# Sharing the low-part subtraction of the attention probabilities between VectorE and GpSimd in the forgetting-attention layer

A Trainium2 kernel in raw Bass, reviewed for correctness before it was run.

## The reference

~~~python
import math
import jax, jax.numpy as jnp
from jax import lax
import numpy as np
D_MODEL = 1024
BATCH = 1
SEQ = 1024
DEPTH = 2
CHUNK = 64
N_A = DEPTH // 2
N_B = DEPTH - N_A
HEAD_DIM = 64
H_A = D_MODEL // HEAD_DIM
D_ATT = H_A * HEAD_DIM
Q_BLOCK = 128
H_B = D_MODEL // HEAD_DIM
KV_B = 4
GROUP_B = H_B // KV_B
WINDOW = 128
N_WIN_CHUNKS = WINDOW // CHUNK
D_FF = 2816
CONV_W = 3
EPS = 1e-6
NEG = -1e30
kernel_name = "yoco_fox_swa_sink_convffn_adaln"
def _rmsnorm(x, g):
    xf = x.astype(jnp.float32)
    y = xf * lax.rsqrt(jnp.mean(xf * xf, axis=-1, keepdims=True) + EPS)
    return (y * g.astype(jnp.float32)).astype(x.dtype)
def _modulate(x, g, shift, scale):
    return _rmsnorm(x, g) * (1.0 + scale[:, None, :]) + shift[:, None, :]
def _alibi_slopes(n_heads):
    return jnp.exp2(-8.0 * (jnp.arange(n_heads, dtype=jnp.float32) + 1.0) / n_heads)
def _forgetting_attention(h, w_in, b_f, w_o):
    B, S, _ = h.shape
    proj = h @ w_in
    q = proj[..., :D_ATT].reshape(B, S, H_A, HEAD_DIM)
    k = proj[..., D_ATT:2 * D_ATT].reshape(B, S, H_A, HEAD_DIM)
    v = proj[..., 2 * D_ATT:3 * D_ATT].reshape(B, S, H_A, HEAD_DIM)
    logf = jax.nn.log_sigmoid((proj[..., 3 * D_ATT:] + b_f).astype(jnp.float32))
    F = jnp.cumsum(logf, axis=1)
    F_k = F.transpose(0, 2, 1)
    nb = S // Q_BLOCK
    qb = q.reshape(B, nb, Q_BLOCK, H_A, HEAD_DIM).transpose(1, 0, 2, 3, 4)
    Fb = F.reshape(B, nb, Q_BLOCK, H_A).transpose(1, 0, 3, 2)
    kpos = jnp.arange(S)
    scale = 1.0 / math.sqrt(HEAD_DIM)
    def block(args):
        qi, Fi, i = args
        s = jnp.einsum('bqhd,bkhd->bhqk', qi, k).astype(jnp.float32) * scale
        s = s + Fi[..., None] - F_k[:, :, None, :]
        qpos = i * Q_BLOCK + jnp.arange(Q_BLOCK)
        s = jnp.where(kpos[None, :] <= qpos[:, None], s, NEG)
        p = jax.nn.softmax(s, axis=-1).astype(v.dtype)
        return jnp.einsum('bhqk,bkhd->bqhd', p, v)
    o = lax.map(block, (qb, Fb, jnp.arange(nb)))
    o = o.transpose(1, 0, 2, 3, 4).reshape(B, S, D_ATT)
    return o @ w_o
def _band(t):
    B, S, G, Dh = t.shape
    nc = S // CHUNK
    prev = jnp.pad(t[:, :S - CHUNK], ((0, 0), (CHUNK, 0), (0, 0), (0, 0)))
    cur = t.reshape(B, nc, CHUNK, G, Dh)
    prev = prev.reshape(B, nc, CHUNK, G, Dh)
    return jnp.concatenate([prev, cur], axis=2)
def _shared_kv(x, c_act, g, ada_w, ada_b, w_kv):
    B, S, _ = x.shape
    mod = c_act @ ada_w + ada_b
    shift, scale = jnp.split(mod, 2, axis=-1)
    h = _modulate(x, g, shift, scale)
    kv = h @ w_kv
    k = kv[..., :KV_B * HEAD_DIM].reshape(B, S, KV_B, HEAD_DIM)
    v = kv[..., KV_B * HEAD_DIM:].reshape(B, S, KV_B, HEAD_DIM)
    return _band(k), _band(v)
def _swa_sinks(h, w_q, sinks, w_o, k_band, v_band):
    B, S, _ = h.shape
    nc = S // CHUNK
    q = (h @ w_q).reshape(B, nc, CHUNK, KV_B, GROUP_B, HEAD_DIM)
    s = jnp.einsum('bnqgrd,bnkgd->bngrqk', q, k_band).astype(jnp.float32) / math.sqrt(HEAD_DIM)
    qi = jnp.arange(CHUNK)
    kj = jnp.arange(N_WIN_CHUNKS * CHUNK)
    dist = jnp.abs(qi[:, None] + CHUNK - kj[None, :]).astype(jnp.float32)
    slopes = _alibi_slopes(H_B).reshape(KV_B, GROUP_B)
    s = s - slopes[None, None, :, :, None, None] * dist[None, None, None, None]
    valid = (jnp.arange(nc)[:, None] > 0) | (kj[None, :] >= CHUNK)
    s = jnp.where(valid[None, :, None, None, None, :], s, NEG)
    sink = sinks.astype(jnp.float32).reshape(KV_B, GROUP_B)[None, None, :, :, None, None]
    m = jnp.maximum(jnp.max(s, axis=-1, keepdims=True), sink)
    e = jnp.exp(s - m)
    denom = jnp.sum(e, axis=-1, keepdims=True) + jnp.exp(sink - m)
    p = (e / denom).astype(v_band.dtype)
    o = jnp.einsum('bngrqk,bnkgd->bnqgrd', p, v_band).reshape(B, S, H_B * HEAD_DIM)
    return o @ w_o
def _conv_ffn(h, w_up, conv_w, conv_b, w_down):
    S = h.shape[1]
    u = h @ w_up
    up = jnp.pad(u, ((0, 0), (CONV_W - 1, 0), (0, 0)))
    conv = conv_b + sum(conv_w[j] * up[:, j:j + S] for j in range(CONV_W))
    gate, val = jnp.split(conv, 2, axis=-1)
    return (jax.nn.silu(gate) * val) @ w_down
def setup_inputs(seed: int = 0) -> dict:
    key = jax.random.key(seed)
    ks = jax.random.split(key, 24)
    D = D_MODEL
    nrm = jax.random.normal
    f32 = jnp.float32
    return {
        "x": nrm(ks[0], (BATCH, SEQ, D), f32),
        "c": nrm(ks[1], (BATCH, D), f32),
        "ada_w": nrm(ks[2], (DEPTH, D, 6 * D), f32) * (0.5 * D ** -0.5),
        "ada_b": nrm(ks[3], (DEPTH, 6 * D), f32) * 0.02,
        "norm1_g": 1.0 + 0.02 * nrm(ks[4], (DEPTH, D), f32),
        "norm2_g": 1.0 + 0.02 * nrm(ks[5], (DEPTH, D), f32),
        "a_w_in": nrm(ks[6], (N_A, D, 3 * D_ATT + H_A), f32) * D ** -0.5,
        "a_b_f": 2.0 + 0.5 * nrm(ks[7], (N_A, H_A), f32),
        "a_w_o": nrm(ks[8], (N_A, D_ATT, D), f32) * D_ATT ** -0.5,
        "kv_ada_w": nrm(ks[9], (D, 2 * D), f32) * (0.5 * D ** -0.5),
        "kv_ada_b": nrm(ks[10], (2 * D,), f32) * 0.02,
        "kv_norm_g": 1.0 + 0.02 * nrm(ks[11], (D,), f32),
        "kv_w": nrm(ks[12], (D, 2 * KV_B * HEAD_DIM), f32) * D ** -0.5,
        "b_w_q": nrm(ks[13], (N_B, D, H_B * HEAD_DIM), f32) * D ** -0.5,
        "b_sinks": nrm(ks[14], (N_B, H_B), f32),
        "b_w_o": nrm(ks[15], (N_B, H_B * HEAD_DIM, D), f32) * (H_B * HEAD_DIM) ** -0.5,
        "ffn_w_up": nrm(ks[16], (DEPTH, D, 2 * D_FF), f32) * D ** -0.5,
        "ffn_conv_w": nrm(ks[17], (DEPTH, CONV_W, 2 * D_FF), f32) * CONV_W ** -0.5,
        "ffn_conv_b": nrm(ks[18], (DEPTH, 2 * D_FF), f32) * 0.02,
        "ffn_w_down": nrm(ks[19], (DEPTH, D_FF, D), f32) * D_FF ** -0.5,
        "final_g": 1.0 + 0.02 * nrm(ks[20], (D,), f32),
    }
def reference(x, c, ada_w, ada_b, norm1_g, norm2_g, a_w_in, a_b_f, a_w_o,
              kv_ada_w, kv_ada_b, kv_norm_g, kv_w, b_w_q, b_sinks, b_w_o,
              ffn_w_up, ffn_conv_w, ffn_conv_b, ffn_w_down, final_g):
    c_act = jax.nn.silu(c)
    k_band = v_band = None
    for l in range(DEPTH):
        mod = c_act @ ada_w[l] + ada_b[l]
        sh1, sc1, g1, sh2, sc2, g2 = jnp.split(mod, 6, axis=-1)
        if l == N_A:
            k_band, v_band = _shared_kv(x, c_act, kv_norm_g, kv_ada_w, kv_ada_b, kv_w)
        h = _modulate(x, norm1_g[l], sh1, sc1)
        if l < N_A:
            y = _forgetting_attention(h, a_w_in[l], a_b_f[l], a_w_o[l])
        else:
            j = l - N_A
            y = _swa_sinks(h, b_w_q[j], b_sinks[j], b_w_o[j], k_band, v_band)
        x = x + g1[:, None, :] * y
        h = _modulate(x, norm2_g[l], sh2, sc2)
        x = x + g2[:, None, :] * _conv_ffn(h, ffn_w_up[l], ffn_conv_w[l], ffn_conv_b[l], ffn_w_down[l])
    return _rmsnorm(x, final_g)
_drawn_inputs = setup_inputs
def setup_inputs(seed=0):
    import zlib
    import numpy as np
    out = dict(_drawn_inputs(seed))
    spreads = {}
    factors = {'norm1_g': 8.0,
     'norm2_g': 6.618,
     'kv_ada_b': 8.0,
     'kv_norm_g': 8.0,
     'b_sinks': 4.38,
     'ffn_conv_b': 7.198,
     'final_g': 2.937}
    for name, (base, spread) in spreads.items():
        noise = np.random.default_rng([zlib.crc32(name.encode()), seed]).standard_normal(out[name].shape)
        drawn = base * np.exp(spread * noise) if base else spread * noise
        out[name] = __import__('jax').numpy.asarray(drawn.astype(out[name].dtype))
    for name, factor in factors.items():
        out[name] = (out[name] * factor).astype(out[name].dtype)
    return out
~~~

## The kernel before

This version passed the check below.

Parts that the change does not touch are left out, as marked.

~~~python
from contextlib import ExitStack
import numpy as np
import concourse.bass as bass
from concourse import mybir
F32 = mybir.dt.float32
F32R = mybir.dt.float32r
ALU = mybir.AluOpType
ACT = mybir.ActivationFunctionType
P = 128
D = 1024
S = 1024
HALF = 512
KT = D // P
HD = 64
NH = D // HD
KV = 4
CH = 64
FF = 2816
FT = FF // P
NG = 4
EPS = 1e-6
NEG = -1e30
QSCALE = 1.0 / 8.0
W_ATT_A = 0
W_OUT_A = W_ATT_A + 6 * NG
W_FFN = [W_OUT_A + 8, 0]
W_KV = W_FFN[0] + 3 * FT
W_Q_B = W_KV + 4
W_OUT_B = W_Q_B + 8
W_FFN[1] = W_OUT_B + 8
W_TILES = W_FFN[1] + 3 * FT
RAW = 2
SPL = 3
M_SH1, M_SC1, M_G1, M_SH2, M_SC2, M_G2 = (8 * i for i in range(6))
M_L1 = 48
M_KV = 96
G_N1, G_N2, G_KV, G_FIN = 0, 16, 32, 40
TASKS = [(0, kb) for kb in range(4)] + [(1, kb) for kb in range(8)]
NT = len(TASKS)
LAG = 3
NP = 4
MAXIMA = [(i, 0) for i in range(8)] + [(i, 1) for i in range(4, 8)]
NM = len(MAXIMA)
MAX_V = [0, 0, 0, 3, 3, 3, 3, 0]
MAX_K = (1, 4, 7)
MAX_T = [2, 1, 1, 1, 1, 1, 1, 2, 2, 0, 0, 0]
V_EARLY = 3
V_TASK = 4 * NT - V_EARLY
PREFACE = 16
FILL = [2] * 16 + [1] * 24 + [2] * 4
FILL_FIRST = [1] * 40 + [2] * 4
PAIR_LOADS = {27: (0, 1, 2), 28: (3, 4), 30: (5,), 33: (6,)}
PAIR_SPLITS = {28: (0,), 29: (1,), 30: (2,), 31: (3,), 32: (4,), 33: (5,)}
OUT_BESIDE = {30: (0,), 31: (1,), 32: (2,), 33: (3,), 34: (4, 5)}
PAIRS_BEHIND = [6, 7]
OUT_BEHIND = [6]
LOAD_6 = 34
X_EARLY = {28: 0, 30: 1}
ADA_EARLY = 27
CB_EARLY = 34
ROWS_EARLY = (38, 40, 43, 45)
OUT_A_BESIDE = {25: (0,), 28: (1,), 31: (2,), 34: (3,), 37: (4,), 40: (5,), 44: (6,)}
PAIRS = FT
NORMAL = 2
PRODUCTS = [("A11", "B11", 3), ("A12", "B21", 0), ("S1", "T1", 1), ("S2", "T2", 3), ("S4", "B22", 1),
            ("A22", "T4", 2), ("S3", "T3", 3)]
T_AT = {"T1": 0, "T3": 1, "T2": 2, "T4": 3}
BLOCKS = 4 * NORMAL + 9 * (PAIRS - NORMAL) + 4
AHEAD = 2
G2_EARLY = 4
def ada_steps(p):
    if p in (2, 3):
        return 4 * (p - 2), 4, p - 2, p == 2
    if 4 <= p < 20:
# ... lines 75 to 94 left out
LAST = 6
SQ_0 = [0, 8, 18, 34, 44]
SS_0 = [0, 0, 7, 19, 26]
H_0 = [0, 8, 24, 40, 48]
T_0 = [0, 8, 24, 40, 40]
SUM_OUT, SUM_DOWN = 3, 2
SUM_NEXT = {1: 3, 2: 4, 3: 3}
def out_count(layer, m, h):
    return 10 * layer + (m + 1 if m < LAST else LAST + 2 * h + m - LAST + 1)
def maxima_at(counts, at):
    a = sum(counts[:at])
    return range(a, a + counts[at])
def task_span(t):
    c, kb = TASKS[t]
    lo = max(kb * P, c * HALF)
    return lo, (c + 1) * HALF - lo
def qk_part(n):
    return n % 2, n % 4 // 2
def qk_pos(n):
    pair = n // 4
    if pair == 0:
        return 2 + n % 2
    return 6 * (pair // 2) + 4 * (pair % 2) + n % 2
def qk_steps(g, T):
    fill, done = (FILL, 0) if g else (FILL_FIRST, PREFACE)
    if T >= len(fill):
        return []
    a = done + sum(fill[:T])
    steps = range(a, min(a + fill[T], 4 * KT) if g == NG - 1 else a + fill[T])
    return [(8 * g + 4 + i // KT, i % KT) for i in steps]
def qk_done(g, T):
    return [n for n, k in (qk_steps(g, T - 1) if T else []) if k == KT - 1]
def program(nc, x_t, c_row, ada_t, mod_b, gains, w_stream, w_f, b_f, sinks, conv, ident, mask,
            stair, alibi, out_t):
    ctx = ExitStack()
    with ctx:
        base = (nc.sbuf_base + 63) // 64 * 64
        K_ = 1024
        def at(name, shape, dt, kb):
            return nc.alloc_sbuf_tensor_at(name, shape, dt, offset=base + int(kb * K_))
        def sem(name):
            return ctx.enter_context(nc.semaphore(name))
        H = at("H", [P, KT, 2, S], F32R, 0)
        Hf = at("Hf", [P, KT, 2, S], F32, 0)
        ada_raw0 = at("ada_raw0", [P, KT, 2, D], F32, 0)
        cb0 = at("cb0", [P, D], F32, 160)
        X = at("X", [P, KT, S], F32, 64)
        w_raw = at("w_raw", [P, RAW, 1024], F32, 96)
        w_spl = at("w_spl", [P, SPL, 2, 1024], F32R, 104)
        QS = [at(f"QS{i}", [P, 2, S], F32R, kb) for i, kb in enumerate((64, 80))]
        QM = [at(f"QM{i}", [P, 2, S], F32R, kb) for i, kb in enumerate((72, 88))]
        KS = [at(f"KS{i}", [P, 2, S], F32R, kb) for i, kb in enumerate((128, 144))]
        KL = [at(f"KL{i}", [P, 2, S], F32R, kb) for i, kb in enumerate((136, 152))]
        V = at("V", [P, KT, 2, 6, HD], F32R, 160)
        negF = at("negF", [P, 2, S], F32, 184)
        PH = [at(f"PH{i}", [P, HALF], F32R, 192 + 2 * i) for i in range(NP)]
        PF = [at(f"PF{i}", [P, HALF], F32, 200 + 2 * i) for i in range(NP)]
        PL = [at(f"PL{i}", [P, HALF], F32R, 200 + 2 * i) for i in range(NP)]
# ... lines 153 to 173 left out
        Y = at("Y", [P, KT, S], F32, 0)
# ... lines 175 to 177 left out
        TB = at("TB", [P, 4, 2, 4, HALF], F32R, 128)
# ... lines 179 to 190 left out
        PAD = CH
        KSB = at("KSB", [P, KV, PAD + S], F32R, 128)
        KLB = at("KLB", [P, KV, PAD + S], F32R, 145)
        VB = at("VB", [P, 8, KV, 2, HD], F32R, 162)
        VBs = at("VBs", [P, 8, KV, 2, HD], F32R, 64)
        QB = at("QB", [P, 2, S // CH, 2, CH], F32R, 80)
        PB = [at(f"PB{i}", [P, 4, P], F32, kb) for i, kb in enumerate((178, 180, 196))]
        PTB = [at(f"PTB{i}", [P, 2, 512], F32R, kb) for i, kb in enumerate((182, 200))]
# ... lines 199 to 201 left out
        CB = 215.5
# ... lines 203 to 226 left out
        BK = [ctx.enter_context(nc.psum_tensor(f"bank{i}", [P, 4, HALF], F32)) for i in range(2)]
# ... lines 228 to 231 left out
        PV_BANK, PJ_BANK = 6, 7
        dO = nc.dram_tensor("scratch_o", [8, P, S], F32).ap()
        dX = nc.dram_tensor("scratch_x", [KT, P, S], F32).ap()
        dF = nc.dram_tensor("scratch_f", [16, S], F32).ap()
        dC = nc.dram_tensor("scratch_c", [1, D], F32).ap()
# ... lines 237 to 259 left out
        sum_ps = sem("sum_ps")
        rt_done = sem("rt_done")
        rs_done = sem("rs_done")
        t_done = sem("t_done")
        h_hi = sem("h_hi")
        h_lo = sem("h_lo")
        z_v = sem("z_v")
        z_a = sem("z_a")
        f_ps = sem("f_ps")
        f_out = sem("f_out")
        const_r = sem("const_r")
        nf_in = [sem(f"nf_in{i}") for i in range(2)]
        qk_ps = sem("qk_ps")
        qk_hi = sem("qk_hi")
        qk_lo = sem("qk_lo")
        v_ps = sem("v_ps")
        v_hi = sem("v_hi")
        v_lo = sem("v_lo")
        m_ps = sem("m_ps")
        s_read = sem("s_read")
        nm_done = sem("nm_done")
        mt_ps = sem("mt_ps")
        m_rows = sem("m_rows")
        s_ps = sem("s_ps")
        p_exp = sem("p_exp")
        p_hi = sem("p_hi")
        p_lo = sem("p_lo")
        pv_ps = sem("pv_ps")
        o_ln = sem("o_ln")
        o_rec = sem("o_rec")
        o_add = sem("o_add")
        o_out = [sem(f"o_out{i}") for i in range(2)]
        o_outB = [[sem(f"o_outB{i}{e}") for e in range(2)] for i in range(2)]
        o_in = [sem(f"o_in{k}") for k in range(KT)]
        o_hi = sem("o_hi")
        o_lo = sem("o_lo")
        wo_ps = sem("wo_ps")
        wo_ev = sem("wo_ev")
        up_ps = sem("up_ps")
        b_hi = sem("b_hi")
        b_ready = sem("b_ready")
        b_used = sem("b_used")
        s_sum = sem("s_sum")
        tt_f = sem("tt_f")
        tt_hi = sem("tt_hi")
        tt_lo = sem("tt_lo")
        u_copy = sem("u_copy")
        c_sum = sem("c_sum")
        adaf_in = [sem(f"adaf_in{i}") for i in range(2)]
        cv0 = sem("cv0")
        cv1 = sem("cv1")
        cv2 = sem("cv2")
        silu_done = sem("silu_done")
        prod = sem("prod")
        hid_hi = sem("hid_hi")
# ... lines 315 to 342 left out
        def ada_done(m):
            return ADA_1 + 3 * m + min(m, G2_EARLY)
        MODS = [(G_N1, M_SC1, M_SH1), (G_N2, M_SC2, M_SH2), (G_KV, M_KV + 8, M_KV),
                (G_N1 + 8, M_L1 + M_SC1, M_L1 + M_SH1), (G_N2 + 8, M_L1 + M_SC2, M_L1 + M_SH2)]
        def tile_order(pos):
            return pos - 3 * FT * sum(pos >= w0 + 3 * FT for w0 in W_FFN)
        def block_at(layer, b, part, lo=0, hi=HALF):
            u = (W_FFN[layer] + b // 2) % SPL
# ... lines 351 to 378 left out
        def _(sp):
# ... lines 380 to 398 left out
            for pos in range(3, W_TILES):
                if pos in (W_KV + 2, W_KV + 3):
                    store_x(pos - W_KV - 2)
                if pos == W_KV + 3:
                    sp.dma_start(bias_s[:], alibi).then_inc(bias_in, 16)
                if pos == W_OUT_A + 4:
                    for pr in range(KT - 2):
                        if pr == 0:
                            sp.wait_ge(qk_ps, 8 * NG)
                        for e in range(2):
                            sp.wait_ge(o_out[e], 16 * (pr + 1))
                        sp.dma_start(Hf[:, pr, 1], dO[pr]).then_inc(o_in[pr], 16)
                layer = sum(pos - RAW >= w0 for w0 in W_FFN) - 1
                if layer >= 0 and pos - RAW < W_FFN[layer] + 3 * FT:
                    sp.wait_ge(b_ready, BLOCKS * layer + last_block_of(pos - RAW - W_FFN[layer]) + 1)
# ... lines 414 to 422 left out
        def _(pool):
            def split(pos, u, raw_value, free):
# ... lines 425 to 436 left out
                for q in range(0, 1024, 256):
                    last = pool.tensor_tensor(w_spl[:, u % SPL, 1, q:q + 256], w_raw[:, u % RAW, q:q + 256],
                                              w_spl[:, u % SPL, 0, q:q + 256].bitcast(F32), ALU.subtract)
                last.then_inc(w_ready, 1)
            def split_vg(pos):
# ... lines 442 to 445 left out
                for k in range(4):
                    last = pool.tensor_tensor(lo[:, k], raw[:, k], hi[:, k].bitcast(F32), ALU.subtract)
                last.then_inc(w_ready, 1)
            pool.wait_ge(set_done, 1)
# ... lines 450 to 476 left out
            def ffn(layer):
                w0, n0 = W_FFN[layer], BLOCKS * layer
                def low(b, src):
                    pool.wait_ge(b_hi, n0 + b + 1)
                    for q in (0, 256):
                        last = pool.tensor_tensor(block_at(layer, b, 1, q, q + 256), src[:, q:q + 256],
                                                  block_at(layer, b, 0, q, q + 256).bitcast(F32), ALU.subtract)
                    last.then_inc(b_ready, 1)
                def blocks(dst, x, y, op):
# ... lines 486 to 500 left out
                                           ALU.mult).then_inc(b_hi, 1)
                        low(b, raw_at(layer, t, half))
                for p in range(NORMAL, PAIRS):
                    t, b, n = pair_tile(p), pair_block(p), 4 * strassen_count(layer, p)
                    a11, a12 = raw_at(layer, t, 0), raw_at(layer, t, 1)
                    a21, a22 = raw_at(layer, t + 1, 0), raw_at(layer, t + 1, 1)
                    low(b, a11)
                    low(b + 1, a12)
                    raw(t + 1)
                    blocks(S3f[:], a11, a21, ALU.subtract)
                    pool.wait_ge(s_sum, n + 1)
                    blocks(a21, a21, a22, ALU.add)
                    pool.wait_ge(s_sum, n + 2)
                    pool.wait_ge(b_ready, n0 + b + 2)
                    blocks(a11, a21, a11, ALU.subtract)
                    pool.wait_ge(s_sum, n + 3)
                    blocks(a12, a12, a11, ALU.subtract)
                    low(b + 2, a21)
                    low(b + 3, a11)
                    low(b + 4, a12)
                    low(b + 5, a22)
                    low(b + 6, S3f[:])
                    for s in range(2):
                        low(b + 7 + s, raw_at(layer, t + 2, s))
                for half in range(2):
                    for s in range(2):
                        low(BLOCKS - 4 + 2 * half + s, raw_at(layer, 3 * FT - 2 + half, s))
            for pos in range(6, W_OUT_A + 3):
                tile(pos)
            for pr in range(KT - 1):
                pool.wait_ge(o_in[pr], 16)
                for q in range(0, S, 256):
                    last = pool.tensor_scalar(H[:, pr, 0, q:q + 256], Hf[:, pr, 1, q:q + 256], 1.0, 1.0, ALU.mult, ALU.mult)
                last.then_inc(o_hi, 1)
                pool.wait_ge(o_hi, pr + 1)
                for q in range(0, S, 256):
                    last = pool.tensor_tensor(H[:, pr, 1, q:q + 256], Hf[:, pr, 1, q:q + 256],
                                              H[:, pr, 0, q:q + 256].bitcast(F32), ALU.subtract)
                last.then_inc(o_lo, 1)
            for pos in range(W_OUT_A + 3, W_FFN[0]):
                tile(pos)
            def add_squares(n, m, h):
                pool.wait_ge(sq_done, SQ_0[n] + 8 * h + m + 1)
                first = ss[:, half_of(h)]
                if m == 1:
                    first = sq_at(n, 0, h)
                else:
                    pool.wait_ge(ss_done, SS_0[n] + 6 * h + m - 1)
                for q in (0, 256):
                    last = pool.tensor_tensor(ss[:, h * HALF + q:h * HALF + q + 256], first[:, q:q + 256],
                                              sq_at(n, m, h)[:, q:q + 256], ALU.add)
                last.then_inc(ss_done, 1)
            ffn(0)
            tile(W_KV)
            for m in range(1, 7):
                add_squares(2, m, 0)
            for m in range(1, 4):
# ... lines 558 to 568 left out
        def _(pe):
# ... lines 570 to 662 left out
            def maximum(h, c):
# ... lines 664 to 679 left out
                k0 = half * HALF
                n = min(HALF, (i + 1) * P - k0)
                diagonal = half == i // 4
                last = pe.matmul(bank(c % 2, 0, n), QS[pp][:, e, i * P:i * P + P], KS[pp][:, e, k0:k0 + n],
# ... lines 684 to 691 left out
            def score(g, T):
                h, t = 4 * g + T // NT, T % NT
                pp, e, n_task = h // 2 % 2, h % 2, 4 * NT * g + T
                c, kb = TASKS[t]
                lo, n = task_span(t)
                if t in (0, 4):
                    pe.wait_ge(m_rows, 2 * h + 1 + t // 4)
                if n_task == 0:
                    pe.wait_ge(rows_set, 6)
                if n_task >= 2:
                    pe.wait_ge(p_exp, n_task - 1)
                b = 4 + n_task % 2
                first = pe.matmul(bank(b, 0, n), KS[pp][:, e, kb * P:kb * P + P], QS[pp][:, e, lo:lo + n],
                                  start=True, stop=False)
                if T == 0 and g:
                    first.then_inc(w_used, 2)
                for p in qk_done(g, T):
                    if p % 4 >= 2:
                        first.then_inc(w_used, 1)
                diagonal = kb >= 4 * c
                last = pe.matmul(bank(b, 0, n), KL[pp][:, e, kb * P:kb * P + P], QM[pp][:, e, lo:lo + n],
                                 start=False, stop=True)
                if diagonal:
                    last = pe.matmul(bank(b, 0, P), mask_r[:], id_r[:], start=False, stop=True,
                                     skip_group_check=True)
                last.then_inc(s_ps, 1)
            def value(g, T):
                h, t = 4 * g + T // NT, T % NT
                hl, n_task = T // NT, 4 * NT * g + T
                c, kb = TASKS[t]
                lo, n = task_span(t)
                chunk = 2 * h + c
                pe.wait_ge(p_lo, n_task + 1)
                if T < NT:
                    pe.wait_ge(v_lo, 8 * g + kb + 1 if g else 8)
                if kb == 0 and chunk >= 2:
                    pe.wait_ge(o_add, chunk - 1)
                dst = bank(2 + chunk % 2, lo - c * HALF, HALF)
                e = hl % 2
                high = V[:, kb, hl // 2, e:e + 2, :].rearrange("p a b -> p (a b)")
                low = V[:, kb, hl // 2, 3 + e:5 + e, :].rearrange("p a b -> p (a b)")
                slot = n_task % NP
                pe.matmul(dst, high, PH[slot][:, 0:n], start=(kb == 0), stop=False, skip_group_check=True)
                pe.matmul(dst, low, PH[slot][:, 0:n], start=False, stop=False, skip_group_check=True)
                pe.matmul(dst, high, PL[slot][:, 0:n], start=False, stop=(kb >= 4 * c),
                          skip_group_check=True).then_inc(pv_ps, 1)
            def out_step(layer, m, k, release=0):
                for hh in range(2):
                    last = product(bank(4 + 2 * ((m + 1) % 2) + hh), w_tile([W_OUT_A, W_OUT_B][layer] + m),
                                   h_cols(hh * HALF, HALF), [k], release=release * (hh == 0))
                if k == KT - 1:
                    last.then_inc(wo_ps, 1)
            def out_first(layer, ks):
                for k in ks:
                    if k == 0:
                        pe.wait_ge(w_ready, tile_order([W_OUT_A, W_OUT_B][layer]) + 1)
                        if layer:
                            pe.wait_ge(qB_lo, 16)
                        else:
                            pe.wait_ge(qk_lo, 64)
# ... lines 752 to 761 left out
            turn_max(0)
            for g in range(NG):
                for tt in range(V_EARLY, 8) if g else ():
                    v_step(g, tt)
                    if tt < V_EARLY + LAG:
                        value(g - 1, 4 * NT - LAG + tt - V_EARLY)
                for T in range(4 * NT):
                    hl, t = T // NT, T % NT
                    score(g, T)
                    if T >= LAG:
# ... lines 772 to 779 left out
                    if hl < 3 and t == 10:
                        turn_max(4 * g + hl + 1)
                    if g < NG - 1 and T >= V_TASK:
                        v_step(g + 1, T - V_TASK, False)
                    if g == NG - 1:
                        out_first(0, OUT_A_BESIDE.get(T, ()))
            for T in range(4 * NT - LAG, 4 * NT):
                value(NG - 1, T)
            def out_tile(layer, m):
                pe.wait_ge(w_ready, tile_order([W_OUT_A, W_OUT_B][layer] + m) + 1)
                if m >= 2:
                    pe.wait_ge(wo_ev, 10 * layer + m - 1)
                for k in range(KT):
                    out_step(layer, m, k, int(k == 0))
            def out_last(layer):
                for h in range(2):
                    for m in (LAST, LAST + 1):
                        if h == 0:
                            pe.wait_ge(w_ready, tile_order([W_OUT_A, W_OUT_B][layer] + m) + 1)
                            pe.wait_ge(wo_ev, 10 * layer + m - 1)
                        for k in range(KT):
                            last = product(bank(4 + 2 * ((m + 1) % 2) + h), w_tile([W_OUT_A, W_OUT_B][layer] + m),
                                           h_cols(h * HALF, HALF), [k], release=int(k == 0 and (m == LAST) != (h == 1)))
                            if k == KT - 1:
# ... lines 804 to 806 left out
            def out_two(layer, ks):
                out_first(layer, ks)
                pe.wait_ge(w_ready, tile_order([W_OUT_A, W_OUT_B][layer] + 1) + 1)
                if layer:
                    pe.wait_ge(o_addB, 64)
                else:
                    pe.wait_ge(p_exp, NT * NH)
                for k in range(KT - 1):
                    out_step(layer, 1, k)
# ... lines 816 to 1039 left out
        def _(act):
# ... lines 1041 to 1172 left out
            def v_high(g, j):
                b, tt = (6 + j % 2, j) if g else ((4 + j) % 8, (4 + j) % 8)
                act.wait_ge(v_ps, 8 * g + (j if g else tt) + 1)
                if g:
                    act.wait_ge(pv_ps, 4 * NT * g - 7 + j)
                nc.scalar.activation(V[:, tt, :, 0:3:2, :], bank(b, 0, 256).rearrange("p (a e d) -> p a e d", a=2, e=2),
                                     ACT.Copy).then_inc(v_hi, 1)
            def exp_task(g, T):
                h, n_task = 4 * g + T // NT, 4 * NT * g + T
                c, kb = TASKS[T % NT]
                n = task_span(T % NT)[1]
                act.wait_ge(s_ps, n_task + 1)
                if n_task >= NP:
                    act.wait_ge(pv_ps, n_task - NP + 1)
                nc.scalar.activation(PF[n_task % NP][:, 0:n], bank(4 + n_task % 2, 0, n), ACT.Exp,
                                     bias=negFT[:, kb, h:h + 1]).then_inc(p_exp, 1)
            def high_task(g, T):
                n_task = 4 * NT * g + T
                n = task_span(T % NT)[1]
                act.wait_ge(p_exp, n_task + 1)
                nc.scalar.activation(PH[n_task % NP][:, 0:n], PF[n_task % NP][:, 0:n], ACT.Copy).then_inc(p_hi, 1)
            def log_sums(chunk):
                h, c = chunk // 2, chunk % 2
                act.wait_ge(pv_ps, NT * h + 4 + 8 * c)
                if chunk >= 2:
                    act.wait_ge(o_add, chunk - 1)
# ... lines 1199 to 1286 left out
            nc.scalar.activation(H[:, 7, 0, HALF:S], O_st[:, HALF:S], ACT.Copy).then_inc(o_hi, 1)
            act.wait_ge(pv_ps, NT * NH)
            load_ada(1)
            for j in range(2, 4):
# ... lines 1291 to 1551 left out
        def _(dve):
            V_ = nc.vector
# ... lines 1554 to 1575 left out
            def low(hn, k):
                dve.wait_ge(h_hi, H_0[hn] + k + 1)
                V_.tensor_tensor(H[:, k, 1], hf[:, k % 2], H[:, k, 0].bitcast(F32), ALU.subtract).then_inc(h_lo, 1)
            def half_scaled(hn, k, h):
                n, j = {1: 1, 2: 2, 4: 3}[hn], 8 * h + k
# ... lines 1581 to 1588 left out
            def half_low(hn, k, h):
                dve.wait_ge(h_hi, H_0[hn] + 8 * h + k + 1)
                V_.tensor_tensor(H[:, k, 1, half_of(h)], hf_at(hn, k, h), H[:, k, 0, half_of(h)].bitcast(F32),
                                 ALU.subtract).then_inc(h_lo, 1)
            def second_half(hn):
                for k in range(KT + 1):
# ... lines 1595 to 1624 left out
            V_.tensor_tensor(wvg[:, :, 1, 256:272], wf_raw[:], wvg[:, :, 0, 256:272].bitcast(F32),
                             ALU.subtract).then_inc(vg_in, 1)
            for k in range(KT):
                if k + 1 < KT:
# ... lines 1629 to 1639 left out
            def v_low(g, j):
                b, tt = (6 + j % 2, j) if g else ((4 + j) % 8, (4 + j) % 8)
                dve.wait_ge(v_hi, 8 * g + j + 1)
                V_.tensor_tensor(V[:, tt, :, 3:6:2, :], bank(b, 0, 256).rearrange("p (a e d) -> p a e d", a=2, e=2),
                                 V[:, tt, :, 0:3:2, :].bitcast(F32), ALU.subtract).then_inc(v_lo, 1)
            dve.wait_ge(v_ps, 8)
            for b in range(2):
# ... lines 1647 to 1652 left out
            dve.wait_ge(z_v, 3)
            V_.tensor_scalar(zb[:], zb[:], 0.0, None, ALU.min).then_inc(z_v, 1)
            dve.wait_ge(z_v, 4)
            dve.wait_ge(z_a, 2)
            V_.tensor_tensor(lf[:], zb[:], zl[:], ALU.subtract).then_inc(z_v, 1)
            for j in range(2, 8):
                v_low(0, j)
            def qk_low(n, e):
# ... lines 1661 to 1664 left out
                if is_k:
                    V_.tensor_tensor(KL[pp][0:64, e, cols], rows, KS[pp][0:64, e, cols].bitcast(F32),
                                     ALU.subtract).then_inc(qk_lo, 1)
                else:
                    V_.scalar_tensor_tensor(QS[pp][64:128, e, cols], rows, QSCALE, QS[pp][0:64, e, cols].bitcast(F32),
                                            ALU.mult, ALU.subtract).then_inc(qk_lo, 1)
            def row_max(h, c):
                i, half = MAXIMA[c]
                k0 = half * HALF
                n = min(HALF, (i + 1) * P - k0)
                dve.wait_ge(m_ps, NM * h + c + 1)
                if c == 0:
                    dve.wait_ge(nf_in[h % 2], 16 * (h // 2 + 1))
                V_.tensor_tensor_reduce(bank(c % 2, 0, n), bank(c % 2, 0, n), negF[:, h % 2, k0:k0 + n], 1.0, NEG,
                                        ALU.add, ALU.max, mx[h % 2][:, i + 4 * half:i + 4 * half + 1]
                                        ).then_inc(s_read, 1)
            def negate_max(h):
                m, nm = mx[h % 2], nmx[h % 2]
                dve.wait_ge(s_read, NM * h + NM)
                V_.tensor_tensor(m[:, 4:8], m[:, 4:8], m[:, 8:12], ALU.max).then_inc(nm_done, 1)
                dve.wait_ge(nm_done, 3 * h + 1)
                V_.tensor_scalar(nm[:, 0:8].bitcast(F32R), m[:, 0:8], -1.0, None, ALU.mult).then_inc(nm_done, 1)
                dve.wait_ge(nm_done, 3 * h + 2)
                V_.scalar_tensor_tensor(nm[:, 8:16], m[:, 0:8], -1.0, nm[:, 0:8], ALU.mult,
                                        ALU.subtract).then_inc(nm_done, 1)
            def max_rows(h):
                dve.wait_ge(mt_ps, h + 1)
                for c in range(2):
                    V_.tensor_tensor(QM[h // 2 % 2][64:80, h % 2, half_of(c)].rearrange("p (i q) -> p i q", i=4),
                                     bank(0, 0, P)[0:16][:, None, :].to_broadcast([16, 4, P]),
                                     sel[0:16, 4 * c:4 * c + 4, None].to_broadcast([16, 4, P]), ALU.mult
                                     ).then_inc(m_rows, 1)
            def low_task(g, T):
                n_task = 4 * NT * g + T
                n = task_span(T % NT)[1]
                dve.wait_ge(p_hi, n_task + 1)
                V_.tensor_tensor(PL[n_task % NP][:, 0:n], PF[n_task % NP][:, 0:n], PH[n_task % NP][:, 0:n].bitcast(F32),
                                 ALU.subtract).then_inc(p_lo, 1)
            def normalize(chunk):
                h, c = chunk // 2, chunk % 2
                e = h % 2
                dve.wait_ge(o_rec, chunk + 1)
                if c == 0 and h >= 2:
                    dve.wait_ge(o_out[e], 16 * (h // 2))
                V_.tensor_tensor(O_st[64 * e:64 * e + 64, c * HALF:c * HALF + HALF], bank(2 + chunk % 2)[64 * e:64 * e + 64],
                                 rec[64 * c:64 * c + 64, :], ALU.mult).then_inc(o_add, 1)
            def behind(g, T):
                for chunk in range(8 * g, 8 * g + 7):
                    if T - NT * (chunk // 2 - 4 * g) - 3 - 8 * (chunk % 2) == LAG + 3:
                        normalize(chunk)
            def mods_of_tile(m, rows=None):
                dve.wait_ge(adao_in[m % 2], 16 * (m // 2 + 1))
                if m == 0:
                    dve.wait_ge(cbo_in, 16)
                for i in rows or range(3 + (m < G2_EARLY)):
                    mod_row(ada_raw_o[m % 2][:, i], cbO[:], M_G1 + KT * i + m)
            qk_low(0, 0)
            qk_low(0, 1)
            dve.wait_ge(f_ps, 1)
            V_.tensor_scalar(negFT[:].rearrange("p a b -> p (a b)"), bank(2, 0, P), -1.0, None,
                             ALU.mult).then_inc(z_v, 1)
# ... lines 1726 to 1738 left out
            for n in (4, 5):
                qk_low(n, 0)
                qk_low(n, 1)
            for g in range(NG):
                for tt in range(V_EARLY, 8) if g else ():
                    if tt == V_EARLY:
                        low_task(g - 1, 4 * NT - 1)
                        v_low(g, tt - 1)
                    for c in maxima_at(MAX_V, tt):
# ... lines 1748 to 1753 left out
                    if tt == 6:
                        normalize(8 * g - 1)
                for T in range(4 * NT):
                    hl, t = T // NT, T % NT
                    if T:
                        low_task(g, T - 1)
# ... lines 1760 to 1769 left out
                    for n in qk_done(g, T - 2) if T > 1 else []:
                        qk_low(n, 1)
                    if g < NG - 1 and T > V_TASK:
                        v_low(g + 1, T - V_TASK - 1)
                    if g == NG - 1 and T in ROWS_EARLY:
                        mods_of_tile(0, [ROWS_EARLY.index(T)])
            low_task(NG - 1, 4 * NT - 1)
            normalize(31)
            dve.wait_ge(o_hi, 8)
            V_.tensor_tensor(H[:, 7, 1], O_st[:], H[:, 7, 0].bitcast(F32), ALU.subtract).then_inc(o_lo, 1)
            def out_proj(layer):
                n, hn = 1 + 2 * layer, [1, 4][layer]
# ... lines 1782 to 1824 left out
            def ffn(layer):
                d0, gc = 96 * layer, M_G2 + M_L1 * layer
                def t_sums(kk):
                    f = 12 * layer + 3 * kk
                    if kk:
                        dve.wait_ge(tt_lo, 8 * layer + 2 * kk)
                    V_.tensor_tensor(T13[:], TBf[:, kk, 0, 1:4:2, :], TBf[:, kk, 0, 0:2, :], ALU.subtract).then_inc(tt_f, 1)
                    dve.wait_ge(tt_f, f + 1)
                    V_.tensor_tensor(T24[:, 0], TBf[:, kk, 0, 3, :], T13[:, 0], ALU.subtract).then_inc(tt_f, 1)
                    dve.wait_ge(tt_f, f + 2)
                    V_.tensor_tensor(T24[:, 1], T24[:, 0], TBf[:, kk, 0, 2, :], ALU.subtract).then_inc(tt_f, 1)
                    for i, t in enumerate((T13, T24)):
                        dve.wait_ge(tt_hi, 8 * layer + 2 * kk + i + 1)
                        V_.tensor_tensor(TB[:, kk, 1, 2 * i:2 * i + 2, :], t[:], TB[:, kk, 0, 2 * i:2 * i + 2, :].bitcast(F32),
                                         ALU.subtract).then_inc(tt_lo, 1)
                def taps(p, gv, src):
                    ut, col = 2 * (FT * layer + p) + gv, p + FT * gv
# ... lines 1842 to 1852 left out
                def low_part(it, s):
                    dve.wait_ge(hid_hi, FT * layer + 2 * it + s + 1)
                    V_.tensor_tensor(hid_at(it, s, 1), cV[:, s].rearrange("p (a b) -> p a b", a=2),
                                     hid_at(it, s, 0).bitcast(F32), ALU.subtract).then_inc(hid_lo, 1)
                def sum_of(p, i, copies, b, op, kept):
                    dve.wait_ge(up_ps, up_count(layer, p, i))
                    dve.wait_ge(u_copy, 4 * strassen_count(layer, p) + copies)
                    if op == ALU.subtract:
                        V_.tensor_tensor(bank(b), kept[:], bank(b), op).then_inc(c_sum, 1)
                    else:
# ... lines 1863 to 1900 left out
                for p in range(NORMAL, PAIRS):
# ... lines 1902 to 1926 left out
                    sum_of(p, 6, 4, 3, ALU.add, s5)
                    sum_of(p, 6, 4, 2, ALU.subtract, sU)
                    if p == PAIRS - 1:
                        low_part(FT // 2 - 1, 0)
# ... lines 1931 to 1965 left out
            for i, n in enumerate((0, 2, 1, 3)):
                dve.wait_ge(kb_hi, i + 1)
                for e in range(2):
                    gk = 2 * (n // 2) + e
                    cols = slice(PAD + n % 2 * HALF, PAD + n % 2 * HALF + HALF)
                    last = V_.tensor_tensor(KLB[0:64, gk, cols], bank(n)[64 * e:64 * e + 64],
                                            KSB[0:64, gk, cols].bitcast(F32), ALU.subtract)
                last.then_inc(kb_lo, 1)
            for k in range(KT):
                low(3, k)
            for b in range(4):
                dve.wait_ge(kb_hi, 4 + b + 1)
                V_.tensor_tensor(VB[:, 2 * b:2 * b + 2, :, 1, :],
                                 bank(4 + b).rearrange("p (t h d) -> p t h d", t=2, h=4),
                                 VB[:, 2 * b:2 * b + 2, :, 0, :].bitcast(F32), ALU.subtract).then_inc(kb_lo, 1)
            dve.wait_ge(h_hi, H_0[4])
            V_.memset(VBs[0:64, 0].bitcast(F32), 0.0)
            def q_low(hp, hh):
                dve.wait_ge(qB_hi, 2 * hp + hh + 1)
                ch = slice(8 * hh, 8 * hh + 8)
                for e in range(2):
                    rows = bank(q_bank(hp, hh))[64 * e:64 * e + 64].rearrange("p (n q) -> p n q", q=CH)
                    last = V_.scalar_tensor_tensor(QB[64:128, hp % 2, ch, e, :], rows, QSCALE,
                                                   QB[0:64, hp % 2, ch, e, :].bitcast(F32), ALU.mult, ALU.subtract)
                last.then_inc(qB_lo, 1)
            q_low(0, 0)
            q_low(0, 1)
            dve.wait_ge(bias_in, 16)
            def pair_low(k):
                dve.wait_ge(o_hi, 8 + k + 1)
                V_.tensor_tensor(H[:, k, 1], Hf[:, k, 1], H[:, k, 0].bitcast(F32), ALU.subtract).then_inc(o_lo, 1)
            for u in range(35):
                if u < 32:
# ... lines 1999 to 2015 left out
                if 2 <= u <= 33:
                    v = u - 2
                    dve.wait_ge(ptB_hi, v + 1)
                    V_.tensor_tensor(PTB[v % 2][:, 1], bank(2 + v % 2), PTB[v % 2][:, 0].bitcast(F32),
                                     ALU.subtract).then_inc(ptB_lo, 1)
                if 1 <= u <= 32:
                    v = u - 1
# ... lines 2023 to 2052 left out
INPUTS = ["x_t", "c_row", "ada_t", "mod_b", "gains", "w_stream", "w_f", "b_f", "sinks", "conv",
          "ident", "mask", "stair", "alibi"]
def layout(i):
# ... lines 2056 to 2064 left out
    tiles = []
    for g in range(NG):
        pair = [stationary(wq, 2 * g), stationary(wk, 2 * g)]
        tiles += pair + moving(wv, 256 * g) if g else moving(wv, 0) + pair
# ... lines 2069 to 2106 left out
def kernel(**inputs):
# ... lines 2108 to 2112 left out
    for name in INPUTS:
        v = np.ascontiguousarray(laid[name])
        arrays[f"in_{name}"] = v
        args.append(nc.dram_tensor(f"in_{name}", v.shape, mybir.dt.from_np(v.dtype), kind="ExternalInput").ap())
    args.append(nc.dram_tensor("out_0", (KT, P, S), F32, kind="ExternalOutput").ap())
# ... lines 2118 to 2121 left out
~~~

## The change

Each attention task splits its exponentials into a high part `PH` and a low part `PL = PF - PH`, and until now VectorE computed every low part. The change gives a chosen set of tasks in the first three head groups (`POOL_LOWS`) to GpSimd, which has spare time between weight-tile splits. GpSimd signals these on a new semaphore `p_pool`, VectorE skips them, and TensorE waits on whichever engine produced the low part. The expected count for each engine comes from `pool_low_count` and `dve_low_count`.

~~~diff
--- before.py
+++ after.py
@@ -43,8 +43,10 @@
 NM = len(MAXIMA)
 MAX_V = [0, 0, 0, 3, 3, 3, 3, 0]
 MAX_K = (1, 4, 7)
 MAX_T = [2, 1, 1, 1, 1, 1, 1, 2, 2, 0, 0, 0]
+POOL_LOWS = [range(4, 23, 2), range(12, 23, 2), range(12, 23, 2), ()]
+POOL_BEFORE = [sum(len(s) for s in POOL_LOWS[:g]) for g in range(NG)]
 V_EARLY = 3
 V_TASK = 4 * NT - V_EARLY
 PREFACE = 16
 FILL = [2] * 16 + [1] * 24 + [2] * 4
@@ -121,8 +123,12 @@
         return []
     a = done + sum(fill[:T])
     steps = range(a, min(a + fill[T], 4 * KT) if g == NG - 1 else a + fill[T])
     return [(8 * g + 4 + i // KT, i % KT) for i in steps]
+def pool_low_count(g, T):
+    return POOL_BEFORE[g] + sum(t <= T for t in POOL_LOWS[g])
+def dve_low_count(g, T):
+    return 4 * NT * g + T + 1 - pool_low_count(g, T)
 def qk_done(g, T):
     return [n for n, k in (qk_steps(g, T - 1) if T else []) if k == KT - 1]
 def program(nc, x_t, c_row, ada_t, mod_b, gains, w_stream, w_f, b_f, sinks, conv, ident, mask,
             stair, alibi, out_t):
@@ -283,8 +289,9 @@
         s_ps = sem("s_ps")
         p_exp = sem("p_exp")
         p_hi = sem("p_hi")
         p_lo = sem("p_lo")
+        p_pool = sem("p_pool")
         pv_ps = sem("pv_ps")
         o_ln = sem("o_ln")
         o_rec = sem("o_rec")
         o_add = sem("o_add")
@@ -524,10 +531,21 @@
                         low(b + 7 + s, raw_at(layer, t + 2, s))
                 for half in range(2):
                     for s in range(2):
                         low(BLOCKS - 4 + 2 * half + s, raw_at(layer, 3 * FT - 2 + half, s))
+            def probability_lows(g):
+                for T in POOL_LOWS[g]:
+                    slot, n = (4 * NT * g + T) % NP, task_span(T % NT)[1]
+                    pool.wait_ge(p_hi, 4 * NT * g + T + 1)
+                    for q in range(0, n, 256):
+                        w = min(256, n - q)
+                        last = pool.tensor_tensor(PL[slot][:, q:q + w], PF[slot][:, q:q + w],
+                                                  PH[slot][:, q:q + w].bitcast(F32), ALU.subtract)
+                    last.then_inc(p_pool, 1)
             for pos in range(6, W_OUT_A + 3):
                 tile(pos)
+                if pos % 6 == 1 and pos < W_OUT_A:
+                    probability_lows(pos // 6 - 1)
             for pr in range(KT - 1):
                 pool.wait_ge(o_in[pr], 16)
                 for q in range(0, S, 256):
                     last = pool.tensor_scalar(H[:, pr, 0, q:q + 256], Hf[:, pr, 1, q:q + 256], 1.0, 1.0, ALU.mult, ALU.mult)
@@ -720,9 +738,12 @@
                 hl, n_task = T // NT, 4 * NT * g + T
                 c, kb = TASKS[t]
                 lo, n = task_span(t)
                 chunk = 2 * h + c
-                pe.wait_ge(p_lo, n_task + 1)
+                if T in POOL_LOWS[g]:
+                    pe.wait_ge(p_pool, pool_low_count(g, T))
+                else:
+                    pe.wait_ge(p_lo, dve_low_count(g, T))
                 if T < NT:
                     pe.wait_ge(v_lo, 8 * g + kb + 1 if g else 8)
                 if kb == 0 and chunk >= 2:
                     pe.wait_ge(o_add, chunk - 1)
@@ -1694,8 +1715,10 @@
                                      bank(0, 0, P)[0:16][:, None, :].to_broadcast([16, 4, P]),
                                      sel[0:16, 4 * c:4 * c + 4, None].to_broadcast([16, 4, P]), ALU.mult
                                      ).then_inc(m_rows, 1)
             def low_task(g, T):
+                if T in POOL_LOWS[g]:
+                    return
                 n_task = 4 * NT * g + T
                 n = task_span(T % NT)[1]
                 dve.wait_ge(p_hi, n_task + 1)
                 V_.tensor_tensor(PL[n_task % NP][:, 0:n], PF[n_task % NP][:, 0:n], PH[n_task % NP][:, 0:n].bitcast(F32),
~~~

## The check

The check is the build for the chip, then a run in the instruction-level simulator with its race detector on. The run must end, and the outputs must be finite and agree with the reference within bounds. The ways it can end:

A. it passes
B. a data race: two accesses to the same memory (SBUF, PSUM or DRAM) that nothing orders, a PSUM bank conflict among them
C. a semaphore race: a wait that different increments can meet, or an increment or clear that is not ordered with a wait and can change what the wait sees
D. deadlock or hang: instructions wait on each other for ever, whether the build finds the cycle, the simulator stops, or the run times out
E. NaN or inf turns up in an output or on the way
F. wrong values: finite, but they differ from the reference by more than the check allows
G. a read of memory that was never written or still holds another tile's data, or an access out of bounds
H. the build refuses the kernel: no space, an operand or instruction that the hardware rules do not allow, or a check of the builder such as low-precision accumulation
I. the chip stops the program with an error

## The review, before the run

**Counts.** `POOL_LOWS` has 10, 6, 6 and 0 entries, so `POOL_BEFORE` is [0, 10, 16, 22]. For a GpSimd task, `pool_low_count(g, T)` is its ordinal in GpSimd's order. For the rest, `dve_low_count` is `48g + T + 1` minus the GpSimd tasks so far, which matches the `p_lo` increments left after the early return in `low_task`. The tail `low_task(g - 1, 4 * NT - 1)` has T = 47, which is never in a set. Safe.

**Data hazards on PF/PH/PL.** `PL` and `PF` share an address, and the GpSimd update is in place, elementwise, in pieces of 256.
- RAW: `pool.wait_ge(p_hi, 4 * NT * g + T + 1)` follows both the exponential and the high copy.
- TensorE reads after `p_pool`.
- ScalarE reuses the slot after `act.wait_ge(pv_ps, n_task - NP + 1)`, which is behind the matmul that waited on GpSimd.

Widths come from `task_span` (512, 384, 256, 128), and `min(256, n - q)` covers them. The operands are in SBUF, which GpSimd can reach. The arithmetic is unchanged. Safe.

**Lost transitive order.** TensorE no longer learns VectorE's progress from these tasks. The visible bank reuses have their own waits (`o_add`, `m_rows`, `v_lo`). A small race risk remains in omitted lines.

**GpSimd program order, the place of least trust.** GpSimd is now on TensorE's critical path, but it still runs `tile(pos)` in order. `probability_lows(0)` comes after `tile(6)` and `tile(7)`, because `pos % 6 == 1` first holds at 7.

`w_spl` has `SPL = 3` slots. Tile 7 takes slot 1, which held tile 4, so its split must wait for tile 4's release on `w_used`. The wait itself is in omitted lines, but the slot cannot be rewritten safely without it.

When tile 4 is released:
- `qk_pos(4) = qk_pos(6) = 4`, so products n = 4 and n = 6 both read tile 4.
- `PREFACE = 16` steps finish only n = 4 and 5.
- With `FILL_FIRST` at one step per trip, n = 6 covers steps 16 to 23, which are trips T = 0 to 7.
- `qk_done(0, 8) = [6]`, and 6 % 4 = 2, so `first.then_inc(w_used, 1)` sits on the first matmul of `score(0, 8)`.

What TensorE needs before that point:
- Values trail by `LAG = 3`, so `value(0, 4)` runs in trip 7, before `score(0, 8)`.
- 4 is in `POOL_LOWS[0] = range(4, 23, 2)`, so it executes `pe.wait_ge(p_pool, 1)`.

The cycle:
1. TensorE stands at `value(0, 4)` until GpSimd finishes low task 4.
2. GpSimd stands in `tile(7)` until `score(0, 8)` releases tile 4.
3. `score(0, 8)` is behind `value(0, 4)` in TensorE's queue.

Nothing else raises `w_used` for tile 4 in between. VectorE and ScalarE then stall too, because `exp_task(0, 8)` needs `pv_ps >= 5`, which `value(0, 4)` would supply.

**The other groups escape.** In group 1, `FILL` runs two steps per trip. Tile 13 follows tile 10, whose last product n = 14 ends at T = 11 and is released by `score(1, 12)`. The first GpSimd task is 12, needed by `value(1, 12)` in trip 15. Group 2 has the same shape. By the same rule group 0 could start no earlier than T = 5, since `value(0, 5)` runs in trip 8 after `score(0, 8)`. The even set starting at 4 is one trip too early.

**Later tiles.** Tile 8 reuses tile 5's slot, released by `score(0, 16)`, and is needed only at T = 45. This would be safe if the kernel got that far.

The fault is an unsatisfiable set of waits, one of the causes the Trainium skill's "Debugging Trainium Hangs" lists. It does not depend on timing.

Chances: A 4%, B 2%, C 1%, D 91%, E 0%, F 1%, G 0%, H 1%, I 0%.

Forecast: D

## The result

The version deadlocked.

~~~text
DeadlockException: Deadlock detected!
simulate(): machine quiescent with 29 timeline(s) still parked — deadlock:
  core 0 I-16210: parked on SemWait { wait: SyncWait { sync_type: semaphore, id: 159, ant_name: Some("s_ps"), wait_mode: sem_ge_imm, wait_value: Some(9), wait_reg: None }, receive_overhead_ns: 4 }
  core 0 I-189: parked on SemWait { wait: SyncWait { sync_type: semaphore, id: 103, ant_name: Some("w_ready"), wait_mode: sem_ge_imm, wait_value: Some(8), wait_reg: None }, receive_overhead_ns: 0 }
  core 0 I-21104: parked on SemWait { wait: SyncWait { sync_type: semaphore, id: 154, ant_name: Some("m_ps"), wait_mode: sem_ge_imm, wait_value: Some(21), wait_reg: None }, receive_overhead_ns: 7 }
  core 0 I-21106: parked on DeviceAcquire { device: Engine { engine: DVE, component: WAIT_STAGE }, role: OTHER, parts: DeviceParts { mask: 65535, mode: 0 } }
  core 0 I-21108: parked on DeviceAcquire { device: Engine { engine: DVE, component: WAIT_STAGE }, role: OTHER, parts: DeviceParts { mask: 65535, mode: 0 } }
  core 0 I-21110: parked on DeviceAcquire { device: Engine { engine: DVE, component: WAIT_STAGE }, role: OTHER, parts: DeviceParts { mask: 65535, mode: 0 } }
  core 0 I-21112: parked on DeviceAcquire { device: Engine { engine: DVE, component: WAIT_STAGE }, role: OTHER, parts: DeviceParts { mask: 65535, mode: 0 } }
  core 0 I-21114: parked on DeviceAcquire { device: Engine { engine: DVE, component: WAIT_STAGE }, role: OTHER, parts: DeviceParts { mask: 65535, mode: 0 } }
  core 0 I-21116: parked on DeviceAcquire { device: Engine { engine: DVE, component: WAIT_STAGE }, role: OTHER, parts: DeviceParts { mask: 65535, mode: 0 } }
  core 0 I-21118: parked on DeviceAcquire { device: Engine { engine: DVE, component: WAIT_STAGE }, role: OTHER, parts: DeviceParts { mask: 65535, mode: 0 } }
  core 0 I-21120: parked on DeviceAcquire { device: Engine { engine: DVE, component: ISSUE_QUEUE }, role: OTHER, parts: DeviceParts { mask: 65535, mode: 0 } }
  core 0 I-25238: parked on DeviceAcquire { device: Engine { engine: DVE, component: WAIT_STAGE }, role: OTHER, parts: DeviceParts { mask: 65535, mode: 0 } }
  core 0 I-3704: parked on SemWait { wait: SyncWait { sync_type: semaphore, id: 163, ant_name: Some("p_pool"), wait_mode: sem_ge_imm, wait_value: Some(1), wait_reg: None }, receive_overhead_ns: 12 }
  core 0 I-694: parked on SemWait { wait: SyncWait { sync_type: semaphore, id: 104, ant_name: Some("w_used"), wait_mode: sem_ge_imm, wait_value: Some(5), wait_reg: None }, receive_overhead_ns: 35 }
~~~

## The repair

A later version passed the same check. Against the failing version:

~~~diff
--- before.py
+++ after.py
@@ -38,19 +38,19 @@
 TASKS = [(0, kb) for kb in range(4)] + [(1, kb) for kb in range(8)]
 NT = len(TASKS)
 LAG = 3
 NP = 4
 MAXIMA = [(i, 0) for i in range(8)] + [(i, 1) for i in range(4, 8)]
 NM = len(MAXIMA)
 MAX_V = [0, 0, 0, 3, 3, 3, 3, 0]
 MAX_K = (1, 4, 7)
 MAX_T = [2, 1, 1, 1, 1, 1, 1, 2, 2, 0, 0, 0]
-POOL_LOWS = [range(4, 23, 2), range(12, 23, 2), range(12, 23, 2), ()]
+POOL_LOWS = [range(13, 24, 2), range(15, 24, 2), range(15, 24, 2), ()]
 POOL_BEFORE = [sum(len(s) for s in POOL_LOWS[:g]) for g in range(NG)]
 V_EARLY = 3
 V_TASK = 4 * NT - V_EARLY
 PREFACE = 16
 FILL = [2] * 16 + [1] * 24 + [2] * 4
 FILL_FIRST = [1] * 40 + [2] * 4
 PAIR_LOADS = {27: (0, 1, 2), 28: (3, 4), 30: (5,), 33: (6,)}
 PAIR_SPLITS = {28: (0,), 29: (1,), 30: (2,), 31: (3,), 32: (4,), 33: (5,)}
 OUT_BESIDE = {30: (0,), 31: (1,), 32: (2,), 33: (3,), 34: (4, 5)}
~~~

## Why

**The lines.** Two choices collide: the set `range(4, 23, 2)` for group 0, and the place where GpSimd does that work.

~~~python
for pos in range(6, W_OUT_A + 3):
    tile(pos)
    if pos % 6 == 1 and pos < W_OUT_A:
        probability_lows(pos // 6 - 1)
~~~

The condition first holds at `pos` 7. GpSimd's order is therefore `tile(6)`, `tile(7)`, then `probability_lows(0)`, whose first task is T = 4.

**TensorE's order.** Each trip issues `score(g, T)` and then, with `LAG = 3`, the value three tasks back. `value(0, 4)` stands in trip 7, and `score(0, 8)` opens trip 8 behind it.

**What releases tile 4.** `w_spl` has `SPL = 3` slots, so tile 7 takes the slot of tile 4.
- Tile 4 feeds the products n = 4 and n = 6.
- `PREFACE = 16` steps finish n = 4 and 5. `FILL_FIRST` then gives one step per trip, so the last step of n = 6 falls in trip 7.
- `qk_done(0, 8)` is `[6]`. The release, `first.then_inc(w_used, 1)`, sits on the first matmul of `score(0, 8)`.

**The cycle.** TensorE waits at `value(0, 4)` for GpSimd's first low part. GpSimd waits in `tile(7)` for the release carried by `score(0, 8)`, which is behind `value(0, 4)` in TensorE's queue.

Before the change `value(0, 4)` waited for VectorE on `p_lo`, so GpSimd could sit in `tile(7)` through trip 7 without harm.

**The message.**
- `p_pool`, value 1, is `pool_low_count(0, 4)`: TensorE at `value(0, 4)`.
- `w_used`, value 5, is 7 - 3 + 1: tiles 0 to 4 released. The wait line is left out of the listing, but the number fits GpSimd in `tile(7)`.
- `s_ps`, value 9, is ScalarE in `exp_task(0, 8)`, with `score(0, 8)` never issued. ScalarE got past the wait for 8, so `score(0, 7)` had completed.
- `m_ps`, value 21, is 12 + 8 + 1: VectorE in `row_max(1, 8)`, with the other VectorE entries queued behind it.
- `w_ready`, value 8, needs tile 7 split. It fits the load of tile 9 into one of the `RAW = 2` raw slots, though that wait is also left out.

**The repair.** Only `POOL_LOWS` changes. Group 0 now starts at T = 13, needed by `value(0, 13)` in trip 16. By then `score(0, 8)` stands far ahead of it in TensorE's queue and has released tile 4, so GpSimd can finish `tile(7)`. The edge from `value` to `score(0, 8)` is gone, so this is a cure. The waits and counting functions are the same, and the counts follow the table.

Group 1 did not need to move for this cycle. Tile 13 reuses the slot of tile 10, which `score(1, 12)` releases. Its first task, 12, was needed only in trip 15. Group 2 has the same shape.

By the same count, any group 0 set starting at T = 5 or later breaks the cycle, since `value(0, 5)` follows `score(0, 8)` in trip 8. Such a smaller repair was not run.

**Not settled.** Nothing shown says why the sets became odd, why groups 1 and 2 moved to 15, or why group 0 moved as far as 13.

## On a chip

The program would hang on a chip too, because the cycle is made of semaphore waits and the fixed order of each engine's instructions, with no dependence on timing. This rests on the code and on the Trainium skill's "Debugging Trainium Hangs", which lists an unsatisfiable set of semaphore waits as a cause of hangs; no run on a chip is shown.

## The review in hindsight

The forecast was right, and the tool's two central waits, `p_pool` at 1 and `w_used` at 5, are the two sides of the cycle it drew.

The deciding step was to put both engines' program orders side by side: "`probability_lows(0)` comes after `tile(6)` and `tile(7)`", then to count which trip carries the release of tile 4 and find `score(0, 8)` behind `value(0, 4)`. It inferred the wait inside `tile(7)` from the slot count, since that line is left out, and the value 5 bears this out.

One detail was off. The review says the other engines stall "because `exp_task(0, 8)` needs `pv_ps >= 5`". In the code `act.wait_ge(s_ps, n_task + 1)` comes first, and the message shows ScalarE parked there, at 9. VectorE is parked on `m_ps`, which the review did not mention. Both are victims of the same cycle, so the conclusion is unaffected.

Its bound that group 0 could start at T = 5 agrees with the repair, which starts at 13, but the bound itself was not run.

## What to carry to other kernels

When work moves to another engine, list what that engine does in program order before the moved work, and find what each of those waits depends on. If one of them is released by the consumer at a point after it needs the moved result, the kernel deadlocks, even when all counts and buffer hazards are right. With a rotating buffer, count the trip that frees the reused slot and compare it with the trip that first needs the new producer.
